# A change to a kernel

A Trainium2 kernel in Tile. Each change is traced through the code before it is run; then its result is given, and at the end why.

## The inputs

From the reference program:

~~~python
D_MODEL = 1024
BATCH = 1
SEQ = 256
DEPTH = 1
EPS = 1e-6
CONV_WIDTH = 4
N_BRANCHES = 3
GMLP_WIDTH = D_MODEL
GMLP_GROUPS = 8
GMLP_GROUP_DIM = GMLP_WIDTH // GMLP_GROUPS
GMLP_CHUNK = 128
LRU_WIDTH = D_MODEL
LRU_HEADS = 8
LRU_HEAD_DIM = LRU_WIDTH // LRU_HEADS
LRU_C = 8.0
SSD_WIDTH = D_MODEL
SSD_HEAD_DIM = 64
SSD_HEADS = SSD_WIDTH // SSD_HEAD_DIM
SSD_GROUPS = 4
SSD_HEADS_PER_GROUP = SSD_HEADS // SSD_GROUPS
SSD_STATE = 128
SSD_CHUNK = 128
SSD_CONV_DIM = SSD_WIDTH + 2 * SSD_GROUPS * SSD_STATE
MLP_HIDDEN = 4 * D_MODEL
GMLP_IN = 2 * GMLP_WIDTH
LRU_IN = 2 * LRU_WIDTH
SSD_IN = SSD_WIDTH + SSD_CONV_DIM + SSD_HEADS
GATE_IN = N_BRANCHES * D_MODEL
D_IN = GMLP_IN + LRU_IN + SSD_IN + GATE_IN
SPLIT_POINTS = (GMLP_IN,
                GMLP_IN + LRU_IN,
                GMLP_IN + LRU_IN + SSD_WIDTH,
                GMLP_IN + LRU_IN + SSD_WIDTH + SSD_CONV_DIM,
                GMLP_IN + LRU_IN + SSD_IN)
HEAD_DIM = 64
ATT_HEADS = 8
D_FF = 2816
def setup_inputs(seed=0):
    out = dict(first_inputs(seed))
    for name, value in second_inputs(seed + 1).items():
        if name != "x":
            out[name + "_2"] = value
    return out
def setup_inputs(seed=0):
    import zlib
    import numpy as np
    out = dict(_drawn_inputs(seed))
    spreads = {}
    factors = {'lru_b_r': 8.0,
     'lru_b_i': 6.653,
     'rwkv_w2_2': 2.798,
     'rwkv_k_k_2': 2.768,
     'rwkv_lnx_w_2': 3.679,
     'rwkv_lnx_b_2': 22.2,
     'ffn2_post_g_2': 3.543,
     'attn_out_g_2': 2.824,
     'rwkv_r_k_2': 2.892}
    for name, (base, spread) in spreads.items():
        noise = np.random.default_rng([zlib.crc32(name.encode()), seed]).standard_normal(out[name].shape)
        drawn = base * np.exp(spread * noise) if base else spread * noise
        out[name] = __import__('jax').numpy.asarray(drawn.astype(out[name].dtype))
    for name, factor in factors.items():
        out[name] = (out[name] * factor).astype(out[name].dtype)
    return out
~~~

## The kernel

This version passes the check below. Parts that the changes do not touch are left out, as marked.

~~~python
import numpy as np
from contextlib import ExitStack
import concourse.bass as bass
import concourse.tile as tile
from concourse import mybir
from concourse.masks import make_identity
from concourse._compat import with_exitstack
F = mybir.dt.float32
R = mybir.dt.float32r
I32 = mybir.dt.int32
AF = mybir.ActivationFunctionType
OP = mybir.AluOpType
# ... lines 13 to 19 stand in the diff
        self.nc = nc = tc.nc
        pool = lambda name, bufs: ctx.enter_context(tc.tile_pool(name=name, bufs=bufs))
        self.wrawp = pool("wraw", wraw)
        self.wspp = pool("wsp", wsp)
        self.cp = pool("cp", 1)
        self.bp = pool("bp", slots)
        self.sp = pool("sp", 1)
        self.dp = ctx.enter_context(tc.tile_pool(name="dp", bufs=1, space=bass.MemoryType.DRAM))
        self.ps = ctx.enter_context(tc.tile_pool(name="ps", bufs=4, space=bass.MemoryType.PSUM))
        self.n = 0
        self.chunks, self.loaded, self.taken, self.ahead, self.loading = [], [], 0, 1, iter(())
        self.ident = self.const([P, P], "ident")
        make_identity(nc, self.ident)
        self.neghalf = self.const([P, 8], "neghalf")
        nc.gpsimd.memset(self.neghalf, -0.5)
    def const(self, shape, name, dtype=F):
        return self.cp.tile(shape, dtype, name=name)
    def psum(self, name="b", tag="b"):
        self.n += 1
        return self.ps.tile([P, 512], F, tag=tag, name=f"{name}_{self.n}")
    def m4(self, shape, name, dtype=F):
        self.n += 1
        return self.bp.tile(shape, dtype, tag="m4", name=f"{name}_{self.n}")
    def m2(self, shape, name, dtype=F):
        self.n += 1
        return self.sp.tile(shape, dtype, tag="m2", name=f"{name}_{self.n}", bufs=8)
    def m1(self, shape, name, dtype=F):
        self.n += 1
        return self.sp.tile(shape, dtype, tag="m1", name=f"{name}_{self.n}", bufs=7)
    def sm(self, shape, name, dtype=F):
        self.n += 1
        return self.sp.tile(shape, dtype, tag="sm", name=f"{name}_{self.n}", bufs=16)
    def fpair(self, name, dtype=F):
        return [self.m4([P, 4, S], f"{name}{i}", dtype) for i in range(2)]
    def fhl(self, name):
        return self.fpair(name + "h", R), self.fpair(name + "l", R)
    def plan(self, chunks):
        self.chunks += chunks
    def take(self, *spec):
        if self.taken == len(self.chunks):
            self.chunks.append(spec)
        want = self.chunks[self.taken]
        assert want[0].tensor.name == spec[0].tensor.name and want[1:5] == spec[1:5], (want, spec)
        self.taken += 1
        while len(self.loaded) < min(self.taken + self.ahead, len(self.chunks)):
            self.load()
        self.finish()
        out, self.loaded[self.taken - 1] = self.loaded[self.taken - 1], None
        return out
    def load(self):
        self.finish()
        out = []
        self.loading = self.wstream(out, *self.chunks[len(self.loaded)])
        self.loaded.append(out)
        next(self.loading)
    def step(self):
        next(self.loading, None)
# ... lines 77 to 83 stand in the diff
        raw = self.wrawp.tile([P, kt, ncol], F, tag="raw", name=f"raw_{n}")
# ... lines 85 to 97 stand in the diff
        nc = self.nc
        wh, wl = w
        xh, xl = x
        for k in range(8):
            a = wh[:, k, :m]
            bh, bl = xh[k // 4][:, k % 4, :], xl[k // 4][:, k % 4, :]
            nc.tensor.matmul(out, a, bh, start=k == 0, stop=False)
            nc.tensor.matmul(out, a, bl, start=False, stop=False)
            nc.tensor.matmul(out, wl[:, k, :m], bh, start=False, stop=k == 7)
    def mm_t(self, out, ah, al, w, k, c0, n, start, stop):
        nc = self.nc
        wh, wl = w
        nc.tensor.matmul(out, ah, wh[:, k, c0:c0 + n], start=start, stop=False)
        nc.tensor.matmul(out, ah, wl[:, k, c0:c0 + n], start=False, stop=False)
        nc.tensor.matmul(out, al, wh[:, k, c0:c0 + n], start=False, stop=stop)
    def split(self, hi, lo, src, eng=None):
        nc = self.nc
        nc.scalar.activation(hi, src, AF.Copy)
# ... lines 116 to 122 stand in the diff
        for j in range(width // P):
            ps = self.psum("pf")[:, :S]
            self.mm_f(ps, units[j], x)
            yield j, ps
    def proj_f(self, w, c0, x, then, width=256):
        units = self.take(w, 0, 8, c0, width)
        ps = self.psum("pf")
        for j in range(width // P):
            self.mm_f(ps[:, j * S:(j + 1) * S], units[j], x)
        then(ps)
    def units_t(self, w, c0, x, out):
        xh, xl = x
        out += [self.psum("pt", "a") for _ in range(2)]
        for i in range(2):
            units = self.take(w, i * 512, 4, c0, 512)
            for u in range(2):
                for tok in range(2):
                    ts = slice(tok * P, (tok + 1) * P)
                    for k in (2 * u, 2 * u + 1):
                        self.mm_t(out[tok], xh[i][:, k, ts], xl[i][:, k, ts], units[u], k % 2, 0, 512,
                                  i == 0 and k == 0, i == 1 and k == 3)
                yield
    def proj_t(self, w, c0, x, then):
        ps = []
        for _ in self.units_t(w, c0, x, ps):
            pass
        for tok in range(2):
            then(ps[tok], tok)
    def junk(self, n):
        self.n += 1
        return self.sp.tile([P, n], mybir.dt.bfloat16, tag="m2", name=f"junk_{self.n}", bufs=8)
# ... lines 154 to 159 left out
    def sumsq(self, src, n=D):
        ss = self.sm([P, 1], "ss")
        self.nc.scalar.activation(self.junk(n), src, AF.Square, accum_out=ss)
        return ss
    def turned(self, src, q):
        tp = self.psum("tp")
        for i in range(4):
            self.nc.tensor.transpose(tp[:, i * P:(i + 1) * P], src[:, (q * 4 + i) * P:(q * 4 + i + 1) * P], self.ident)
        return tp
    def turned_split(self, tp, x, tok, q):
        ts = slice(tok * P, (tok + 1) * P)
        self.split(x[0][q][:, :, ts], x[1][q][:, :, ts], tp.rearrange("p (k t) -> p k t", t=P))
    def transposed(self, src, x, tok):
        for q in range(2):
            self.turned_split(self.turned(src, q), x, tok, q)
    def rstd2(self, ss):
        s = self.sm([P, 1], "s1")
        self.nc.vector.tensor_tensor(s, ss[:, 0:1], ss[:, 1:2], op=OP.add)
        return self.rstd_of(s, D, 1e-6)
    def squares(self, src):
        ss = self.sm([P, 2], "ss")
        for c in range(2):
            self.nc.scalar.activation(self.junk(512), src[c], AF.Square, accum_out=ss[:, c:c + 1])
            yield ss
    def scaled_x(self, h, r, gain, x, tok):
        xn = self.m4([P, D], "xn")
        tps = []
        for q in range(2):
            qs = slice(q * 512, (q + 1) * 512)
            self.nc.vector.scalar_tensor_tensor(xn[:, qs], h[:, qs], r, gain[:, qs], op0=OP.mult, op1=OP.mult)
            tps.append(self.turned(xn, q))
# ... lines 191 to 194 left out
    def norm_x(self, h, gain, x, tok):
        for ss in self.squares([h[:, :512], h[:, 512:]]):
            yield
        r = self.rstd2(ss)
        yield
        yield from self.scaled_x(h, r, gain, x, tok)
    def norm_f(self, h, gain):
        x = self.fhl("x")
        for tok in range(2):
            for _ in self.norm_x(h[tok], gain, x, tok):
                pass
        return x
    def added(self, h, acc, post=None, factor=1.0):
        nc = self.nc
        if post is not None:
            for ss in self.squares(acc):
                yield
            r = self.rstd2(ss)
            yield
        for c in range(2):
            cs = slice(c * 512, (c + 1) * 512)
            if post is None:
                nc.vector.tensor_tensor(h[:, cs], acc[c], h[:, cs], op=OP.add)
            else:
                f = self.m2([P, 512], "f")
                nc.vector.scalar_tensor_tensor(f, acc[c], r, post[:, cs], op0=OP.mult, op1=OP.mult)
                if factor == 1.0:
                    nc.vector.tensor_tensor(h[:, cs], h[:, cs], f, op=OP.add)
# ... lines 223 to 313 stand in the diff
        n = sum(r for _, _, r in specs)
        ng = -(-n // P)
        out = pool.tile([P, ng * P], F, name=name)
        stage = self.m1([P, ng, P], "stage")
        nc.gpsimd.memset(stage, 0.0)
        cols = {}
        at = 0
        for key, vec, rows in specs:
            cols[key] = at
            r = 0
            while r < rows:
                g, p0 = divmod(at + r, P)
                m = min(rows - r, P - p0)
                nc.gpsimd.dma_start(stage[p0:p0 + m, g, :],
                                    bass.AP(tensor=vec.tensor, offset=vec.offset + r * P, ap=[[P, m], [1, P]]))
                r += m
            at += rows
        for g in range(ng):
            tp = self.psum("pp")
            nc.tensor.transpose(tp[:, :P], stage[:, g, :], self.ident)
            nc.vector.tensor_copy(out[:, g * P:(g + 1) * P], tp[:, :P])
        return out, cols
    def softplus(self, x, p, n):
        nc = self.nc
        f = lambda s: (self.m1 if n > 64 else self.sm)([p, n], "sp" + s)
        e, s, q, acc = (f(c) for c in "abcd")
        nc.scalar.activation(e, x, AF.Abs)
        nc.scalar.activation(e, e, AF.Exp, scale=-1.0)
# ... lines 342 to 345 left out
        nc.vector.tensor_scalar(acc, q, 1.0 / 17, None, op0=OP.mult)
        for d in (15, 13, 11, 9, 7, 5, 3):
            nc.vector.scalar_tensor_tensor(acc, acc, 1.0 / d, q, op0=OP.add, op1=OP.mult)
        nc.vector.scalar_tensor_tensor(acc, acc, 1.0, s, op0=OP.add, op1=OP.mult)
        nc.vector.tensor_scalar(x, x, 0.0, None, op0=OP.max)
        nc.vector.scalar_tensor_tensor(x, acc, 2.0, x, op0=OP.mult, op1=OP.add)
    def conv(self, ps, dst, fb, wcol, bcol, nb):
        nc = self.nc
        pr = self.par
        tap = lambda k: pr[:, wcol + k * nb + fb:wcol + k * nb + fb + 1]
        nc.scalar.activation(dst, ps, AF.Identity, scale=tap(3), bias=pr[:, bcol + fb:bcol + fb + 1])
# ... lines 357 to 366 stand in the diff
        specs = [("scw", a["ssd_conv_w"], 64), ("scb", a["ssd_conv_b"], 16), ("lcw", a["lru_conv_w"], 32),
                 ("lcb", a["lru_conv_b"], 8), ("br", a["lru_b_r"], 8), ("bi", a["lru_b_i"], 8),
                 ("lam", a["lru_lambda"], 8), ("bg", a["b_gate"], 24)]
        self.par, self.col = self.load_params(specs, "par1", self.b1)
        x = self.norm_f(h, gain)
        self.causal = self.b1.tile([P, P], F, name="causal")
        nc.gpsimd.memset(self.causal, 1.0)
        nc.gpsimd.affine_select(out=self.causal, in_=self.causal, compare_op=OP.is_ge, fill=0.0, base=0,
                                pattern=[[1, P]], channel_multiplier=-1)
        yc = self.ssd(a, x)
# ... lines 377 to 415 stand in the diff
        col = self.col
        w_in = a["w_in"]
        v512 = lambda t: t.rearrange("p (h d) -> p h d", d=64)
        dtw = self.m1([P, 8, 16], "dtw")
        dth = self.m1([P, 8, 16], "dth", R)
        dtl = self.m1([P, 8, 16], "dtl", R)
        nc.gpsimd.dma_start(dtw, w_in[:, 7168:7184].rearrange("(k p) n -> p k n", p=P))
        self.split(dth, dtl, dtw)
        dp = self.psum("dt")
        self.mm_f(dp[:16, :S], (dth, dtl), x, m=16)
# ... lines 426 to 428 left out
        dskip = self.b1.tile([P, 16], F, name="dskip")
        nc.gpsimd.dma_start(dskip, bass.AP(tensor=a["ssd_d"].tensor, offset=a["ssd_d"].offset, ap=[[0, P], [1, 16]]))
# ... lines 431 to 440 left out
        for c in range(2):
            cc = slice(c * P, (c + 1) * P)
            nc.vector.tensor_tensor_scan(cs[:, cc], ones, adt[:, cc], 0.0, op0=OP.mult, op1=OP.add)
        csd = self.dp.tile([16, S], F, name="csd")
        nc.gpsimd.dma_start(csd, cs)
        tp = self.psum("dtT")
        for i, src in enumerate((dt, cs)):
            for c in range(2):
                nc.tensor.transpose(tp[:, (i * 2 + c) * 16:(i * 2 + c + 1) * 16], src[:, c * P:(c + 1) * P],
                                    self.ident[:16, :16])
        dcT = self.b1.tile([P, 4, 16], F, name="dcT")
        nc.vector.tensor_copy(dcT, tp[:, :64].rearrange("p (a h) -> p a h", h=16))
        dtT, csT = dcT[:, 0:2], dcT[:, 2:4]
        ecs = self.b1.tile([P, 16], F, name="ecs")
        nc.scalar.activation(ecs, csT[:, 1], AF.Exp)
        def stream_xbc(dst, chunks):
            for ch in chunks:
                def then(ps):
                    d = dst[:, (2 * ch) % 4:(2 * ch) % 4 + 2]
                    for j in range(2):
                        self.conv(ps[:, j * S:(j + 1) * S], d[:, j], 2 * ch + j, col["scw"], col["scb"], 16)
                    nc.scalar.activation(d, d, AF.Silu)
                self.proj_f(w_in, 5120 + ch * 256, x, then)
# ... lines 464 to 467 left out
        bT = self.m2([P, 512], "bT")
        tp = self.psum("bt")
        for g in range(4):
            nc.tensor.transpose(tp[:, g * P:(g + 1) * P], bF[:, g, :P], self.ident)
# ... lines 472 to 474 left out
        for c in range(2):
# ... lines 476 to 482 left out
            for q in range(2):
# ... lines 484 to 489 left out
                for i in range(8):
                    hd = q * 8 + i
# ... lines 492 to 502 left out
        for q in range(2):
# ... lines 504 to 506 left out
            for c in range(2):
                tp = self.psum("xt")
# ... lines 509 to 558 left out
    def lru(self, a, x):
        nc = self.nc
        col, par, w_in = self.col, self.par, a["w_in"]
# ... lines 562 to 567 left out
        wg = [self.m4([P, 8, P], f"wri{i}") for i in range(2)]
# ... lines 569 to 571 left out
        for q in range(2):
# ... lines 573 to 585 left out
            for dst, i, b in ((rg, 0, "br"), (ig, 1, "bi")):
                for e in range(2):
                    ps = self.psum("ri")
                    for j in range(2):
                        hd = 4 * q + 2 * e + j
# ... lines 591 to 611 left out
    def gmlp(self, a, x):
        nc = self.nc
        w_in = a["w_in"]
# ... lines 615 to 621 left out
        for q in range(2):
            tp = self.psum("ws")
# ... lines 624 to 632 left out
        for c in range(2):
# ... lines 634 to 641 left out
            nc.vector.tensor_scalar(v[c], v[c], mv[:, 0:1], rs, op0=OP.subtract, op1=OP.mult)
            nc.vector.tensor_tensor(v[c], v[c], lng, op=OP.mult)
            nc.vector.tensor_tensor(v[c], v[c], lnb, op=OP.add)
            for q in range(2):
                mp = self.psum("mx")
                for i in range(4):
                    g = q * 4 + i
                    nc.tensor.matmul(mp[:, i * P:(i + 1) * P], v[c][:, g * P:(g + 1) * P], wsT[:, g], start=True, stop=True)
                nc.vector.tensor_tensor(mixed[q][:, :, c * P:(c + 1) * P], mp.rearrange("p (g t) -> p g t", t=P),
                                        bsv[:, q * 4:q * 4 + 4], op=OP.add)
        ya = self.fhl("ya")
        for q in range(2):
            u = self.m4([P, 4, S], "u")
            for ch in range(2):
                self.proj_f(w_in, (2 * q + ch) * 256, x, lambda ps: nc.scalar.activation(
                    u[:, 2 * ch:2 * ch + 2], ps.rearrange("p (k t) -> p k t", t=S), AF.Gelu_apprx_tanh))
            nc.vector.tensor_tensor(u, mixed[q], u, op=OP.mult)
            self.split(ya[0][q], ya[1][q], u)
        return ya
    def merge(self, a, x, branches):
        nc = self.nc
        col, par, w_in = self.col, self.par, a["w_in"]
        merged = self.fpair("merged")
        mg = self.fhl("mg")
        for n, (b, yy, nm) in enumerate(branches):
            gts = self.fpair("gate")
            for ch in range(4):
# ... lines 669 to 673 left out
                self.proj_f(w_in, 7184 + b * 1024 + ch * 256, x, gate_then)
            for ch in range(4):
                def branch_then(ps):
                    bs = slice(2 * ch % 4, 2 * ch % 4 + 2)
# ... lines 678 to 684 left out
                    if n == 2:
                        self.split(mg[0][ch // 2][:, bs], mg[1][ch // 2][:, bs], m)
                self.proj_f(a[nm], ch * 256, yy, branch_then)
        return mg
# ... lines 689 to 702 stand in the diff
            hv = h[:, c * 512:(c + 1) * 512]
            nc.scalar.activation(k.junk(512), hv, AF.Square, accum_out=ss[0][:, c:c + 1])
            nc.vector.tensor_tensor(hv, hv, self.gfin[:, c * 512:(c + 1) * 512], op=OP.mult)
            nc.scalar.activation(k.junk(512), hv, AF.Square, accum_out=ss[1][:, c:c + 1])
            yield
        t, r = k.sm([P, 2], "t"), k.sm([P, 2], "r")
        for i in range(2):
            nc.vector.tensor_tensor(t[:, i:i + 1], ss[i][:, 0:1], ss[i][:, 1:2], op=OP.add)
        nc.vector.tensor_scalar(t, t, 1.0 / D, None, op0=OP.mult)
        nc.vector.tensor_scalar(t[:, 0:1], t[:, 0:1], 1e-6, None, op0=OP.add)
        nc.vector.reciprocal(r[:, 0:1], t[:, 0:1])
        nc.vector.tensor_scalar(t[:, 1:2], t[:, 1:2], r[:, 0:1], 1e-6, op0=OP.mult, op1=OP.add)
        nc.gpsimd.tensor_tensor(r, t, k.neghalf[:, :2], op=OP.pow)
        both = k.sm([P, 1], "both")
# ... lines 717 to 723 stand in the diff
ORDER = """
rrrrrrr rr r rr rr r rr aaaa r aaaa a r aaaa rr a
r a r a r a r a a r a r a a r a a r a
# ... lines 727 to 729 left out
r o r o r o r o r o r o r o r o r r
"""
class Block2:
# ... lines 733 to 748 stand in the diff
                    next(gens[c], None)
# ... lines 750 to 777 stand in the diff
        qkv = yield from self.att_proj(a, x)
        yield from self.att_mix(a, qkv, mix)
    def att_proj(self, a, x):
        nc = self.nc
        w = a["w_in"]
        rope = self.m1([P, 2, 2, 64], "rope")
        nc.sync.dma_start(rope, a["rope"].rearrange("c (t p) d -> p c t d", p=P))
        self.identr = self.mt([P, P], "identr", R)
        nc.vector.tensor_copy(self.identr, self.ident)
        qkT = []
        for i in range(2):
            T = self.m4([P, 4, S], "qkT"[i:i + 1] + "T")
            qkT.append(T)
            def rope_of(ps, tok):
                p4 = ps.rearrange("p (h s d) -> p h s d", s=2, d=32)
                c = rope[:, 0, tok].rearrange("p (s d) -> p s d", d=32).unsqueeze(1).to_broadcast([P, 8, 2, 32])
                q = self.m2([P, 512], "rq")
                q4 = q.rearrange("p (h s d) -> p h s d", s=2, d=32)
                t = self.m2([P, 512], "rt")
# ... lines 797 to 803 left out
            def turn(i, q, tok):
                tp = self.psum("qt", "a")
                for b in range(4):
                    nc.tensor.transpose(tp[:, b * P:(b + 1) * P], q[:, b * P:(b + 1) * P], self.ident)
                nc.scalar.activation(qkT[i][:, :, tok * P:(tok + 1) * P], tp.rearrange("p (b t) -> p b t", t=P), AF.Copy,
                                     scale=0.125 if i == 0 else 1.0)
            ps = []
            for u, _ in enumerate(self.units_t(w, i * 512, x, ps)):
                yield
            if i == 1:
                for tok in range(2):
                    turn(0, rq[tok], tok)
                yield
            rq = [rope_of(ps[tok], tok) for tok in range(2)]
        ps = []
        for u, _ in enumerate(self.units_t(w, 1024, x, ps)):
            yield
        v = self.m4([P, 2, 512], "va")
        for tok in range(2):
            nc.scalar.activation(v[:, tok], ps[tok], AF.Copy)
        raw = self.m2([P, 2, S], "mraw")
        nc.sync.dma_start(raw, a["masks"].rearrange("(t p) d -> p t d", p=P))
        self.mk = self.m4([P, 2, 2, S], "mk", R)
        self.split(self.mk[:, 0], self.mk[:, 1], raw)
        for tok in range(2):
            turn(1, rq[tok], tok)
        yield
        return qkT, v
    def att_mix(self, a, qkv, mix):
# ... lines 833 to 836 left out
        nc.sync.dma_start(og, bass.AP(tensor=g.tensor, offset=g.offset, ap=[[0, P], [1, 512]]))
# ... lines 838 to 840 left out
        def scores(u):
# ... lines 842 to 857 left out
            for j in range(2):
                hd = 2 * (2 * bp + j) + e
                nc.scalar.activation(p[:, j], s3[:, j], AF.Exp, bias=mx[:, j:j + 1], accum_out=den[qt][:, hd:hd + 1])
            work[u] = p
        def turn(u):
            p = work[u]
            tp = self.psum("pT", "a")
            for j in range(2):
                for kt in range(2):
                    nc.tensor.transpose(tp[:, (2 * j + kt) * P:(2 * j + kt + 1) * P], p[:, j, kt * P:(kt + 1) * P], self.ident)
            pT = work[u] = self.m2([P, 2, 2, P], "pT")
            nc.scalar.activation(pT, tp.rearrange("p (j k t) -> p j k t", j=2, k=2), AF.Copy)
        def values(u):
            qt, bp, e = u // 4, u // 2 % 2, u % 2
            for j in range(2):
                hd = 2 * (2 * bp + j) + e
# ... lines 874 to 891 left out
        def given(qt, on):
# ... lines 893 to 895 left out
            tp = self.psum("oT", "a")
            for b in range(4):
                nc.tensor.transpose(tp[:, b * P:(b + 1) * P], on[:, b * P:(b + 1) * P], self.ident)
            ts = slice(qt * P, (qt + 1) * P)
            self.split(mix[0][0][:, :, ts], mix[1][0][:, :, ts], tp.rearrange("p (b t) -> p b t", t=P))
        on = [None, None]
# ... lines 902 to 916 left out
        on[1] = normed(1)
# ... lines 918 to 921 left out
        ps = self.psum("hs")
# ... lines 923 to 933 left out
    def rwkv(self, a, x, mix):
# ... lines 935 to 941 left out
        c0 = self.sm([P, 16], "c0")
        nc.vector.tensor_tensor(c0[:, :15], par[:, col["mp"]:col["mp"] + 15], par[:, col["mn"]:col["mn"] + 15], op=OP.add)
# ... lines 944 to 954 left out
            nc.gpsimd.tensor_scalar(rkh[:, b], masks["heads"], pc("rk", b), 0.5, op0=OP.mult, op1=OP.mult)
        def shift(ps, dst, fb):
            nc.scalar.activation(dst, ps, AF.Copy, scale=c0[:, fb:fb + 1])
            nc.vector.scalar_tensor_tensor(dst[:, 1:], ps[:, :S - 1], pc("mp", fb), dst[:, 1:], op0=OP.mult, op1=OP.add)
# ... lines 959 to 961 left out
        for j, ps in self.units_f(w, 1536 + 1536, x):
# ... lines 963 to 966 left out
        for _, ps in self.units_f(w, 1536 + 1792, x, 128):
# ... lines 968 to 995 left out
        for i, _ in enumerate(stream(0, r, 0)):
# ... lines 997 to 1003 left out
        for i, _ in enumerate(stream(0, r, 1)):
# ... lines 1005 to 1008 left out
        for q, ps in enumerate(self.to_heads(n8)):
# ... lines 1010 to 1021 left out
        def prep(d):
# ... lines 1023 to 1026 left out
                nc.vector.tensor_tensor_scan(cs[:, b, rv], masks["first"][d][:, rv], sig[d][:, b, rv], 0.0,
                                             op0=OP.mult, op1=OP.add)
# ... lines 1029 to 1032 left out
            last = CH - 1 if d == 0 else 0
# ... lines 1034 to 1072 left out
        for lo, hi, win in ((0, 1, lambda b: vc[:, b, :P]), (2, 3, lambda b: vc[:, b, P:]), (1, 2, lambda b: vc[:, b, CH:CH + P]),
                            (3, 0, lambda b: vx[:, b].rearrange("p o s -> p (o s)"))):
            tp = self.psum("vT")
# ... lines 1076 to 1107 left out
        MT = self.wspp.tile([P, 32, 32], F, tag="whi", name="MT")
        MO = [self.m2([P, 16, 32], f"MO{d}") for d in range(2)]
        def gramm(d):
            pv = PV[d] = self.m4([P, 4, NC, CH], f"PV{d}")
            for q in range(2):
# ... lines 1113 to 1115 left out
                for j in range(2):
                    for e in range(2):
                        es = slice(64 * e, 64 * e + 64)
                        ps = self.psum("gr")
                        tp = self.psum("bkT")
# ... lines 1121 to 1157 left out
        for step in range(NC):
# ... lines 1159 to 1234 left out
        for q, ps in enumerate(self.to_heads(n8)):
# ... lines 1236 to 1239 left out
    def rwkv_masks(self):
# ... lines 1241 to 1253 left out
        first = self.mt([P, S + 1], "first")
# ... lines 1255 to 1257 left out
        heads = self.mt([P, P], "heads")
# ... lines 1259 to 1268 left out
        tp = self.psum("hT")
# ... lines 1270 to 1274 left out
    def inverse(self, MT, MO):
        nc = self.nc
        flat = lambda t: t.rearrange("p a b -> p (a b)")
        up = self.m2([P, 16, 32], "up")
        nc.vector.transpose(flat(up), flat(MT[:, 16:]))
        nc.scalar.activation(MT[:, 16:], up, AF.Copy)
        N = self.wspp.tile([P, 32, 32], F, tag="wlo", name="N")
        nc.vector.transpose(N, MT.rearrange("p n f -> p f n"))
        X = self.wspp.tile([P, 32, 32], F, tag="whi", name="X")
        nc.gpsimd.memset(X, 0.0)
        nc.gpsimd.memset(flat(X)[:, ::33], 1.0)
        tmp = self.m1([P, 256], "tmp")
        for j in range(31):
            r, w = 31 - j, j + 1
            t = tmp[:, :r * w].rearrange("p (r w) -> p r w", w=w)
# ... lines 1290 to 1292 left out
        A, B = N, X
        nc.vector.transpose(A.rearrange("p n f -> p f n"), X)
        nc.vector.transpose(flat(B), flat(A))
# ... lines 1296 to 1298 left out
        half = lambda e, hb: slice(64 * e + 32 * hb, 64 * e + 32 * hb + 32)
        for d in range(2):
            sb, tb = (0, 1) if d == 0 else (1, 0)
            ns = slice(16 * d, 16 * d + 16)
            Y, Xd = ((A, B) if d == 0 else (B, A))
# ... lines 1304 to 1308 left out
            Z = self.m2([P, 16, 32], f"Zm{d}")
            for e in range(2):
                nc.scalar.activation(Z[half(e, tb)], ps[half(e, tb)], AF.Copy)
            XT = self.m4([P, 16, CH], f"XT{d}")
            out.append(XT)
            parts.append((sb, tb, Y, Z))
# ... lines 1315 to 1328 left out
class Whole(Core, Block1, Block2):
    pass
@with_exitstack
def tile_kernel(ctx, tc, a, out):
    nc = tc.nc
    k = Whole(ctx, tc, slots=26)
    h = [k.const([P, D], f"h{i}") for i in range(2)]
# ... lines 1336 to 1351 stand in the diff
    pos = np.arange(S, dtype=np.float32)
    inv = np.float32(10000.0) ** (-np.arange(0, 64, 2, dtype=np.float32) / np.float32(64))
    ang = pos[:, None] * inv[None]
# ... lines 1355 to 1360 left out
def kernel(**inputs):
    from concourse import bacc as _bacc
    from concourse import mybir as _mybir
    from concourse import tile as _tile
    from concourse.bass_utils import run_bass_kernel_spmd as _run
# ... lines 1366 to 1373 left out
    for name, v in arrays.items():
        key = f"in_{name}_dram"
        aps[name] = nc.dram_tensor(key, v.shape, _mybir.dt.from_np(v.dtype), kind="ExternalInput").ap()
        feed[key] = v
    out = nc.dram_tensor("out_0_dram", (S, D), _mybir.dt.float32, kind="ExternalOutput").ap()
# ... lines 1379 to 1381 left out
    return np.asarray(r.results[0]["out_0_dram"]).reshape(1, S, D)
~~~

## The check

Each version is built for the chip and then run in the instruction-level simulator with its race detector on. The run must end, and the outputs must be finite and agree with the reference within bounds. A version can fail by a data race, a semaphore race, a deadlock, NaN or inf, wrong values, a read of memory that it has not written, or a refusal by the build. The simulator fills memory that was never written with NaN and refuses most reads of bytes that still belong to an earlier tile. Tile gives a tile its slot at its first write; tiles of one tag take their slots in the order in which the code first writes them, while other ready work may be reordered; a deadlock over slots is found when the kernel is built.

## Change 1, to the kernel above

~~~diff
--- before.py
+++ after.py
@@ -13,7 +13,8 @@
 P = 128
 S = 256
 D = 1024
-AFTER = "dww 00000 000 00 11 01 w 1w01 111111"
+HEAD = (("t", "tp"), ("tmp", "tm"))
+BETWEEN = "dddd" + "A" + "wwwww" + "0000" + "wwwww" + "B" + "wwwwwwwwww" + "tttttttt" + "11" + "tt" + "11"
 class Core:
     def __init__(self, ctx, tc, slots=26, wraw=2, wsp=5):
         self.tc = tc
@@ -77,7 +78,7 @@
     def finish(self):
         for _ in self.loading:
             pass
-    def wstream(self, out, w, r0, kt, c0, ncol, low=None):
+    def wstream(self, out, w, r0, kt, c0, ncol, opts=""):
         nc = self.nc
         self.n += 1
         n = self.n
@@ -85,13 +86,18 @@
         nc.sync.dma_start(raw, w[r0:r0 + kt * P, c0:c0 + ncol].rearrange("(k p) n -> p k n", p=P))
         yield
         for j in range(kt * ncol // 1024):
-            src = raw[:, :, j * P:(j + 1) * P] if kt == 8 else raw[:, j * kt // 2:(j + 1) * kt // 2]
-            shp = [P, 8, P] if kt == 8 else [P, kt // 2, ncol]
-            hi = self.wspp.tile(shp, R, tag="whi", name=f"whi_{n}_{j}")
-            lo = self.wspp.tile(shp, R, tag="wlo", name=f"wlo_{n}_{j}")
+            if kt == 8 and "t" not in opts:
+                src, shp = raw[:, :, j * P:(j + 1) * P], [P, 8, P]
+            else:
+                rows = 1024 // ncol
+                src, shp = raw[:, j * rows:(j + 1) * rows], [P, rows, ncol]
+            if "m" in opts:
+                hi, lo = self.m4(shp, "whi", R), self.m4(shp, "wlo", R)
+            else:
+                hi, lo = [self.wspp.tile(shp, R, tag=f"w{t}", name=f"w{t}_{n}_{j}") for t in ("hi", "lo")]
             nc.scalar.activation(hi, src, AF.Copy)
             yield
-            (nc.gpsimd if low else nc.vector).tensor_tensor(lo, src, hi.bitcast(F), op=OP.subtract)
+            (nc.gpsimd if "p" in opts else nc.vector).tensor_tensor(lo, src, hi.bitcast(F), op=OP.subtract)
             out.append((hi, lo))
             yield
     def mm_f(self, out, w, x, m=P):
@@ -116,7 +122,7 @@
         (eng or nc.vector).tensor_tensor(lo, src, hi.bitcast(F), op=OP.subtract)
     def bcast(self, vec, n=D):
         g = self.m4([P, n], "gain")
-        self.nc.gpsimd.dma_start(g, bass.AP(tensor=vec.tensor, offset=vec.offset, ap=[[0, P], [1, n]]))
+        self.nc.sync.dma_start(g, bass.AP(tensor=vec.tensor, offset=vec.offset, ap=[[0, P], [1, n]]))
         return g
     def units_f(self, w, c0, x, width=256):
         units = self.take(w, 0, 8, c0, width)
@@ -223,91 +229,156 @@
                 else:
                     nc.vector.scalar_tensor_tensor(h[:, cs], f, factor, h[:, cs], op0=OP.mult, op1=OP.add)
             yield
-    def both(self, steps, order):
-        E = mybir.EngineType
-        with self.tc.manual_schedule(engines={E.DVE, E.Activation, E.Pool}):
-            for c in order:
-                if c == "w":
-                    self.step()
-                elif c == "d" and len(self.loaded) < len(self.chunks):
-                    self.load()
-                elif c in "01":
-                    next(steps[int(c)], None)
-            for s in steps:
-                for _ in s:
-                    pass
-    def ffn_loop(self, n, up, wd, then):
-        acc = [[self.psum("acc", "a") for _ in range(2)] for _ in range(2)]
-        def down(s, ah, al, d, tok):
-            ts = slice(tok * P, (tok + 1) * P)
-            for c in range(2):
-                for k in range(2):
-                    self.mm_t(acc[tok][c], ah[:, k, ts], al[:, k, ts], d[k], 0, c * 512, 512,
-                              s == 0 and k == 0, s == n - 1 and k == 1)
-        prev = None
-        for s in range(n):
-            ac = up(s)
-            ah = self.m2([P, 2, S], "ah", R)
-            al = self.m2([P, 2, S], "al", R)
-            self.split(ah.rearrange("p k t -> p (k t)"), al.rearrange("p k t -> p (k t)"), ac)
-            if prev:
-                d = self.take(wd, (s - 1) * 256, 2, 0, 1024)
-                if s < n - 1:
-                    for tok in range(2):
-                        down(*prev, d, tok)
-                else:
-                    self.ahead = 0
-                    last = [(*prev, d), (s, ah, al, self.take(wd, s * 256, 2, 0, 1024))]
-            prev = (s, ah, al)
-            if s == n - 4:
-                then.load()
-        for tok in range(2):
-            for t in last:
-                down(*t, tok)
-        then(acc)
-        self.ahead = 1
-    def ffn_plan(self, n, ups, wd):
+    def weights(self, n):
+        n += self.taken
+        while len(self.loaded) < min(n, len(self.chunks)):
+            self.load()
+            yield
+            for _ in self.loading:
+                yield
+    def between(self, after, acc, downs, head=None):
+        gens = {"0": after.steps(0, acc[0]), "1": after.steps(1, acc[1]), "d": downs, "w": self.weights(4)}
+        if head:
+            gens["t"], gens["u"] = head(after.x, 0), head(after.x, 1)
+        for c in BETWEEN.replace("A", "0" * after.pre_steps).replace("B", "1" * after.pre_steps):
+            next(gens.get(c, iter(())), None)
+        for c in "d01tu":
+            for _ in gens.get(c, ()):
+                pass
+class Ffn:
+    def __init__(self, core, ups, wd, n, head=2, keep=3):
+        self.k, self.ups, self.wd, self.n, self.groups, self.keep = core, ups, wd, n, head, keep
+        self.glu = len(ups) == 2
+        per = 1 if self.glu else 2
+        first = head * per
+        self.heads = [list(range(j * per, (j + 1) * per)) for j in range(head)]
+        seq = [("D", s) for s in range(first - 1)]
+        for s in range(first, n):
+            seq += [("U", s), ("D", s - 1)]
+        self.seq = seq + [("D", n - 1)]
+        self.act = {}
+        self.units = {}
+        self.turned = None
+    def up_chunk(self, j, i, opts):
+        w = self.ups[i % len(self.ups)]
+        return w, 0, 8, (j if self.glu else 2 * j + i) * 256, 256, opts
+    def plan(self):
         out = []
-        for s in range(n + 1):
-            if s < n:
-                out += [(w, 0, 8, s * 256, 256) for w in ups]
-            if s:
-                out.append((wd, (s - 1) * 256, 2, 0, 1024))
+        for j in range(self.groups):
+            out += [self.up_chunk(j, i, HEAD[j][i]) for i in range(2)]
+        for kind, s in self.seq:
+            if kind == "U":
+                out += [(w, 0, 8, s * 256, 256, "") for w in self.ups]
+            else:
+                out.append((self.wd, s * 256, 2, 0, 1024, "m" if s >= self.n - self.keep else ""))
         return out
-    def ffn2nd(self, x, wg, wu, wd, then, ff=2816):
-        nc = self.nc
-        n = ff // 256
-        def up(s):
-            g = self.take(wg, 0, 8, s * 256, 256)
-            u = self.take(wu, 0, 8, s * 256, 256)
-            pg = self.psum("pg")
-            pu = self.psum("pu")
+    def hidden(self, s):
+        t = self.act[s] = self.k.m4([P, 4, S], f"act{s}", R)
+        return t
+    def head(self, x, tok):
+        k, nc = self.k, self.k.nc
+        ts = slice(tok * P, (tok + 1) * P)
+        for j in range(self.groups):
+            ps = k.psum("hd")
+            for i in range(2):
+                if tok == 0:
+                    self.units[j, i] = k.take(*self.up_chunk(j, i, ""))
+                un = self.units[j, i]
+                for q in range(2):
+                    for c in range(4):
+                        k.mm_t(ps[:, i * 256:(i + 1) * 256], x[0][q][:, c, ts], x[1][q][:, c, ts], un[q], c, 0, 256,
+                               q == 0 and c == 0, q == 1 and c == 3)
+                    yield
+                    if i == 0 and q == 1:
+                        self.turn()
+            width = 256 * len(self.heads[j])
+            sg = k.m2([P, width], "sg")
+            if self.glu:
+                nc.scalar.activation(sg, ps[:, :256], AF.Silu)
+                nc.vector.tensor_tensor(sg, ps[:, 256:], sg, op=OP.mult)
+            else:
+                nc.scalar.activation(sg, ps, AF.Relu)
+                nc.gpsimd.tensor_tensor(sg, sg, sg, op=OP.mult)
+            self.turned = j, sg, width, tok
+            yield
+    def turn(self):
+        if self.turned is None:
+            return
+        k, nc = self.k, self.k.nc
+        j, sg, width, tok = self.turned
+        self.turned = None
+        ts = slice(tok * P, (tok + 1) * P)
+        tp = k.psum("ht")
+        for b in range(width // P):
+            nc.tensor.transpose(tp[:, b * P:(b + 1) * P], sg[:, b * P:(b + 1) * P], k.ident)
+        for i, s in enumerate(self.heads[j]):
+            t = self.hidden(s) if tok == 0 else self.act[s]
+            k.split(t[:, :2, ts], t[:, 2:, ts], tp[:, i * 256:(i + 1) * 256].rearrange("p (k t) -> p k t", t=P))
+    def up(self, s, x):
+        k, nc = self.k, self.k.nc
+        ps = []
+        for w in self.ups:
+            un = k.take(w, 0, 8, s * 256, 256)
+            p = k.psum("pu")
             for j in range(2):
-                self.mm_f(pg[:, j * S:(j + 1) * S], g[j], x)
-            for j in range(2):
-                self.mm_f(pu[:, j * S:(j + 1) * S], u[j], x)
-            sg = self.m2([P, 512], "sg")
-            nc.scalar.activation(sg, pg, AF.Silu)
-            nc.vector.tensor_tensor(sg, pu, sg, op=OP.mult)
-            return sg
-        self.ffn_loop(n, up, wd, then)
+                k.mm_f(p[:, j * S:(j + 1) * S], un[j], x)
+            ps.append(p)
+        sg = k.m2([P, 512], "sg")
+        if self.glu:
+            nc.scalar.activation(sg, ps[0], AF.Silu)
+            nc.vector.tensor_tensor(sg, ps[1], sg, op=OP.mult)
+        else:
+            nc.scalar.activation(sg, ps[0], AF.Relu)
+            nc.gpsimd.tensor_tensor(sg, sg, sg, op=OP.mult)
+        t = self.hidden(s)
+        k.split(t[:, :2].rearrange("p k t -> p (k t)"), t[:, 2:].rearrange("p k t -> p (k t)"), sg)
+    def down(self, s, d, tok):
+        ts = slice(tok * P, (tok + 1) * P)
+        a = self.act[s]
+        for c in range(2):
+            for k in range(2):
+                self.k.mm_t(self.acc[tok][c], a[:, k, ts], a[:, 2 + k, ts], d[k], 0, c * 512, 512,
+                            s == 0 and k == 0, s == self.n - 1 and k == 1)
+    def body(self, x, after):
+        k = self.k
+        k.ahead = 1
+        self.last = len(k.chunks)
+        self.acc = [[k.psum("acc", "a") for _ in range(2)] for _ in range(2)]
+        self.kept = []
+        for kind, s in self.seq:
+            if kind == "U":
+                self.up(s, x)
+                continue
+            if s == self.n - self.keep:
+                after.load()
+            if s >= self.n - self.keep - 1:
+                k.ahead = min(2, self.last - k.taken - 1)
+            d = k.take(self.wd, s * 256, 2, 0, 1024)
+            self.down(s, d, 0)
+            if s < self.n - self.keep:
+                self.down(s, d, 1)
+            else:
+                self.kept.append((s, d))
+            self.turn()
+    def tail(self):
+        for s, d in self.kept:
+            self.down(s, d, 1)
+            yield
 class Residual:
-    def __init__(self, core, h, post, factor, pre=None, plan=(), order=AFTER):
-        self.k, self.h, self.post, self.factor, self.pre, self.plan, self.order = core, h, post, factor, pre, plan, order
+    def __init__(self, core, h, post, factor=1.0, pre=None, plan=()):
+        self.k, self.h, self.post, self.factor, self.pre, self.plan = core, h, post, factor, pre, plan
+        self.pre_steps = 5 if post is None else 8
     def load(self):
-        self.k.plan(self.plan)
-        self.gpost = self.k.bcast(self.post)
+        k = self.k
+        k.plan(self.plan)
+        self.gpost = None if self.post is None else k.bcast(self.post)
         if self.pre is not None:
-            self.gpre, self.x = self.k.bcast(self.pre), self.k.fhl("x")
-    def __call__(self, acc):
+            self.gpre, self.x = k.bcast(self.pre), k.fhl("x")
+    def steps(self, tok, acc):
         k = self.k
-        def steps(tok):
-            yield from k.added(self.h[tok], acc[tok], self.gpost, self.factor)
-            if self.pre is not None:
-                yield from k.norm_x(self.h[tok], self.gpre, self.x, tok)
-        k.both([steps(i) for i in range(2)], self.order)
-AFTER_PLAIN = "dww 00 000 00 1 0 1 0 11 w w 11"
-AFTER_END = "dww 00 0 00 1 0 1 0 w w 1"
+        yield from k.added(self.h[tok], acc, self.gpost, self.factor)
+        if self.pre is not None:
+            yield from k.norm_x(self.h[tok], self.gpre, self.x, tok)
 class Block1:
     def load_params(self, specs, name, pool):
         nc = self.nc
@@ -357,10 +428,10 @@
         for k in (2, 1, 0):
             d = 3 - k
             nc.vector.scalar_tensor_tensor(dst[:, d:], ps[:, :S - d], tap(k), dst[:, d:], op0=OP.mult, op1=OP.add)
-    def block1(self, h, a):
+    def block1(self, h, a, nxt):
         with self.tc.tile_pool(name="b1p", bufs=1) as self.b1:
-            return self.block1_in(h, a)
-    def block1_in(self, h, a):
+            return self.block1_in(h, a, nxt)
+    def block1_in(self, h, a, nxt):
         nc, tc = self.nc, self.tc
         w_in = a["w_in"]
         gain = self.bcast(a["norm_mix_g"])
@@ -377,39 +448,29 @@
         yb = self.lru(a, x)
         ya = self.gmlp(a, x)
         mg = self.merge(a, x, ((2, yc, "w_branch_c"), (1, yb, "w_branch_b"), (0, ya, "w_branch_a")))
-        gmlp = self.bcast(a["norm_mlp_g"])
-        x = self.fhl("x")
-        self.plan([(a["w_out"], i * 512, 4, n * 512, 512) for i in range(2) for n in range(2)])
-        self.plan(self.ffn_plan(16, [a["w_mlp_up"]], a["w_mlp_down"]))
+        mlp = Ffn(self, [a["w_mlp_up"]], a["w_mlp_down"], 16)
+        self.plan([(a["w_out"], i * 512, 4, n * 512, 512, "m" if i else "") for i in range(2) for n in range(2)])
+        after = Residual(self, h, None, pre=a["norm_mlp_g"], plan=mlp.plan())
+        after.load()
         acc = [[self.psum("wo", "a") for _ in range(2)] for _ in range(2)]
-        for i in range(2):
-            units = []
-            for n in range(2):
-                self.ahead = 0 if i and n else 1
-                units.append(self.take(a["w_out"], i * 512, 4, n * 512, 512))
-            for tok in range(2):
-                ts = slice(tok * P, (tok + 1) * P)
+        units = {}
+        def products(tok):
+            ts = slice(tok * P, (tok + 1) * P)
+            for i in range(2):
                 for n in range(2):
+                    if tok == 0:
+                        self.ahead = 1 if i * n == 0 else 0
+                        units[i, n] = self.take(a["w_out"], i * 512, 4, n * 512, 512)
                     for k in range(4):
-                        self.mm_t(acc[tok][n], mg[0][i][:, k, ts], mg[1][i][:, k, ts], units[n][k // 2], k % 2, 0, 512,
+                        self.mm_t(acc[tok][n], mg[0][i][:, k, ts], mg[1][i][:, k, ts], units[i, n][k // 2], k % 2, 0, 512,
                                   i == 0 and k == 0, i == 1 and k == 3)
-        def after(tok):
-            yield from self.added(h[tok], acc[tok])
-            yield from self.norm_x(h[tok], gmlp, x, tok)
-        self.both([after(i) for i in range(2)], AFTER_PLAIN)
-        self.ahead = 1
-        def up(s):
-            u = self.take(a["w_mlp_up"], 0, 8, s * 256, 256)
-            pu = self.psum("pu")
-            for j in range(2):
-                self.mm_f(pu[:, j * S:(j + 1) * S], u[j], x)
-            sg = self.m2([P, 512], "sg")
-            nc.scalar.activation(sg, pu, AF.Relu)
-            nc.gpsimd.tensor_tensor(sg, sg, sg, op=OP.mult)
-            return sg
-        end = BlockEnd(self, h, a["final_norm_g"], a["ffn1_pre_g_2"],
-                       self.ffn_plan(11, [a["ffn1_w_gate_2"], a["ffn1_w_up_2"]], a["ffn1_w_down_2"]))
-        self.ffn_loop(16, up, a["w_mlp_down"], end)
+                    yield
+        for _ in products(0):
+            pass
+        self.between(after, acc, products(1), mlp.head)
+        end = BlockEnd(self, h, a["final_norm_g"], a["ffn1_pre_g_2"], nxt.plan())
+        mlp.body(after.x, end)
+        self.between(end, mlp.acc, mlp.tail(), nxt.head)
         return end.x
     def ssd(self, a, x):
         nc = self.nc
@@ -689,14 +750,13 @@
 class BlockEnd:
     def __init__(self, core, h, fin, pre, plan):
         self.k, self.h, self.fin, self.pre, self.plan = core, h, fin, pre, plan
+        self.pre_steps = 3
     def load(self):
         k = self.k
         k.plan(self.plan)
         self.gfin, self.gpre, self.x = k.bcast(self.fin), k.bcast(self.pre), k.fhl("x")
-    def __call__(self, acc):
-        self.k.both([self.steps(i, self.h[i], acc[i]) for i in range(2)], AFTER_END)
-    def steps(self, tok, h, acc):
-        k = self.k
+    def steps(self, tok, acc):
+        k, h = self.k, self.h[tok]
         nc = k.nc
         ss = [k.sm([P, 2], "ss") for _ in range(2)]
         for c, _ in enumerate(k.added(h, acc)):
@@ -717,7 +777,7 @@
         nc.vector.tensor_tensor(both, r[:, 0:1], r[:, 1:2], op=OP.mult)
         yield
         yield from k.scaled_x(h, both, self.gpre, self.x, tok)
-        nc.scalar.activation(h, h, AF.Copy, scale=r[:, 0:1])
+        nc.gpsimd.tensor_scalar(h, h, r[:, 0:1], None, op0=OP.mult)
 NEG = -1e30
 CH = 64
 NC = S // CH
@@ -733,16 +793,17 @@
     def mix_plan(self, w, wo):
         return [(w, 0, 8, c, n) for c, n in ((3072, 256), (3328, 128), (2048, 256), (2304, 256), (1536, 256), (1792, 256),
                                              (2560, 256), (2816, 256))] + [
-            (w, i * 512, 4, c, 512, 1) for c in (0, 512, 1024) for i in range(2)] + [
+            (w, i * 512, 4, c, 512, "p") for c in (0, 512, 1024) for i in range(2)] + [
             (wo, i * 512, 4, n * 512, 512) for i in range(2) for n in range(2)]
-    def mix2(self, x, a, then):
+    def mix2(self, x, a, after, nxt):
         w, wo = a["w_in"], a["w_out"]
-        with self.tc.tile_pool(name="mixp", bufs=1) as self.mp, self.tc.manual_schedule(engines={mybir.EngineType.PE}):
+        with self.tc.tile_pool(name="mixp", bufs=1) as self.mp:
+            self.ahead = 1
             mix = [[None, None], [None, None]]
             acc = [[None, None], [None, None]]
             rw = self.rwkv(a, x, mix)
             at = self.attention(a, x, mix)
-            out = self.w_out(wo, mix, acc, then)
+            out = self.w_out(wo, mix, acc, after)
             gens = dict(r=rw, a=at, o=out)
             for c in ORDER:
                 if c in gens:
@@ -750,28 +811,29 @@
             for g in (at, rw, out):
                 for _ in g:
                     pass
-    def w_out(self, w, mix, acc, then):
-        def products(i, n, tok, units):
-            ts = slice(tok * P, (tok + 1) * P)
-            if i == 0:
-                acc[tok][n] = self.psum("mo", "a")
-            for k in range(4):
-                self.mm_t(acc[tok][n], mix[0][i][:, k, ts], mix[1][i][:, k, ts], units[k // 2], k % 2, 0, 512,
-                          i == 0 and k == 0, i == 1 and k == 3)
-                yield
+        self.between(after, acc, self.w_out_last(mix, acc), nxt.head)
+    def products(self, i, n, tok, units, mix, acc):
+        ts = slice(tok * P, (tok + 1) * P)
+        if i == 0:
+            acc[tok][n] = self.psum("mo", "a")
+        for k in range(4):
+            self.mm_t(acc[tok][n], mix[0][i][:, k, ts], mix[1][i][:, k, ts], units[k // 2], k % 2, 0, 512,
+                      i == 0 and k == 0, i == 1 and k == 3)
+            yield
+    def w_out(self, w, mix, acc, after):
         for n in range(2):
             units = self.take(w, 0, 4, n * 512, 512)
             for tok in range(2):
-                yield from products(0, n, tok, units)
-        then.load()
-        units = [self.take(w, 512, 4, 0, 512)]
-        self.ahead = 0
-        units.append(self.take(w, 512, 4, 512, 512))
-        for tok in range(2):
-            for n in range(2):
-                yield from products(1, n, tok, units[n])
-        then(acc)
-        self.ahead = 1
+                yield from self.products(0, n, tok, units, mix, acc)
+        after.load()
+        self.last_units = []
+        for n in range(2):
+            self.ahead = 1 - n
+            self.last_units.append(self.take(w, 512, 4, n * 512, 512))
+            yield from self.products(1, n, 0, self.last_units[n], mix, acc)
+    def w_out_last(self, mix, acc):
+        for n in range(2):
+            yield from self.products(1, n, 1, self.last_units[n], mix, acc)
     def mt(self, shape, name, dtype=F):
         return self.mp.tile(shape, dtype, name=name)
     def attention(self, a, x, mix):
@@ -1336,16 +1398,21 @@
     x = a["x"]
     for i in range(2):
         nc.sync.dma_start(h[i], x[i * P:(i + 1) * P])
-    x = k.block1(h, a)
     b = {n[:-2]: v for n, v in a.items() if n.endswith("_2")}
     b["rope"], b["masks"] = a["rope"], a["masks"]
-    w = lambda i: [b[f"ffn{i}_{n}"] for n in ("w_gate", "w_up", "w_down")]
-    end1 = Residual(k, h, b["ffn1_post_g"], 0.5, b["mix_pre_g"], k.mix_plan(b["w_in"], b["w_out"]))
-    k.ffn2nd(x, *w(1), end1)
-    end2 = Residual(k, h, b["mix_post_g"], 1.0, b["ffn2_pre_g"], k.ffn_plan(11, w(2)[:2], w(2)[2]))
-    k.mix2(end1.x, b, end2)
-    end3 = Residual(k, h, b["ffn2_post_g"], 0.5)
-    k.ffn2nd(end2.x, *w(2), end3)
+    ffn = [Ffn(k, [b[f"ffn{i}_w_gate"], b[f"ffn{i}_w_up"]], b[f"ffn{i}_w_down"], 11) for i in (1, 2)]
+    with tc.manual_schedule(engines={mybir.EngineType.PE}):
+        x = k.block1(h, a, ffn[0])
+        end = Residual(k, h, b["ffn1_post_g"], 0.5, b["mix_pre_g"], k.mix_plan(b["w_in"], b["w_out"]))
+        ffn[0].body(x, end)
+        k.between(end, ffn[0].acc, ffn[0].tail())
+        x = end.x
+        end = Residual(k, h, b["mix_post_g"], 1.0, b["ffn2_pre_g"], ffn[1].plan())
+        k.mix2(x, b, end, ffn[1])
+        x = end.x
+        end = Residual(k, h, b["ffn2_post_g"], 0.5)
+        ffn[1].body(x, end)
+        k.between(end, ffn[1].acc, ffn[1].tail())
     for i in range(2):
         nc.sync.dma_start(out[i * P:(i + 1) * P], h[i])
 def shape_constants():
~~~

### Trace

1. Hunks in order:
   - Constants: `AFTER` goes; `HEAD` and `BETWEEN` come.
   - `wstream`: `low` becomes the string `opts`. "t" gives row-major units, "m" puts units in tag `m4`, "p" does the subtraction on gpsimd.
   - `bcast`: queue gpsimd becomes sync.
   - `both`, `ffn_loop`, `ffn_plan`, `ffn2nd` are replaced by `weights`, `between` and class `Ffn`. These touch tags `whi`/`wlo` (5 slots), `m4` (26), `m2` (8) and PSUM tags `a` and `b` (4 each).
   - `Residual` and `BlockEnd` become `steps` generators with `pre_steps`.
   - `block1`: w_out products are split by token, with part of the weights in `m4`.
   - `BlockEnd`: the last scaling of `h` moves to gpsimd.
   - `mix2`/`w_out`: token 1's last products move to `w_out_last`.
   - `tile_kernel`: `manual_schedule(engines={PE})` now covers everything.

2. `wstream` shapes. For 256 columns with "t", `rows = 1024 // 256 = 4`, so a unit is [P, 4, 256] and `8*256//1024 = 2` units cover rows 0–3 and 4–7. `head` reads `un[q]` at `c` 0–3 against `x[0][q][:, c, ts]`, which matches. For 1024 columns `rows = 1`, so units are [P, 1, 1024], equal to the old `kt // 2`. For 512 columns `rows = 2`, as before. The `want[1:5]` assert ignores `opts`, so `take` calls without them match the plan. Shapes close.

3. Engines. `hi` is float32r, 4 bytes, in SBUF. The gpsimd subtraction reads only SBUF, and so do the gpsimd square of `sg` and the gpsimd scaling of `h`. The Trainium skill's PSUM page bars GpSimd from PSUM, and none of these touches it. `bcast` on sync is a plain copy with no cast, which is legal there.

4. `weights(4)`. A 256-column chunk takes one step for `load` and its yield, then four from the rest of `wstream`. That is five, so each `wwwww` is one such chunk, and the 20 w's are four chunks. This agrees with two groups of two.

5. `block1`'s w_out. `products(tok)` yields once per (i, n), four times in all. `dddd` therefore finishes token 1 before any `0` or `1` step. The i=0 units (4) sit in `whi` and the i=1 units in `m4`. After `dddd` all are released and group 0 takes four of the five slots. This join closes.

6. `Ffn.body` for n=16. `first = 4`, and the sequence is D0, D1, D2, U4, D3, ..., U14, D13, U15, D14, D15. At the end `m4` holds x (4), act13–15 (3), three kept chunks of 4 tiles (12) and two gains: 21, below 26. `tail` yields three times, so `dddd` completes it and frees the 12 and the 3. Then come x 4, gains 2, `xn` up to 2, group 1 weights 8 and two acts, 18 in all. No shortage.

7. `body` for n=11. At s=7, `ahead = 2` loads D7, U9a and U9b: 6 units against 5 slots. Does this block? The sixth unit waits for D7's first unit, whose matmuls need only act7, that unit and `acc`. None of these needs the sixth unit. PE reaches them before U9. Closed.

8. First FFN to mixing. `weights(4)` loads chunks of widths 256, 128, 256, 256, so 7 units, with no consumer in `between`. The sixth `hi` write waits for a matmul in `rwkv`, which needs x of token 1. Those splits are later in the code, but only PE is under manual schedule, so other ready ACT and DVE work can pass the blocked write. No cycle.

9. Mixing to second FFN is the remaining join. `products` here is
`for k in range(4): self.mm_t(...); yield`, four yields per (i, n). `w_out_last` is
`for n in range(2): yield from self.products(1, n, 1, ...)`, eight yields. `BETWEEN` holds only `dddd`. So `dddd` issues n=0, k=0..3, and n=1 stays unissued until the closing `for c in "d01tu"`. Is anything using that remainder earlier?

10. Values. `B` becomes eight `1` steps. `added` calls `squares(acc)`, which reads `acc[1][1]` on its second trip, then `scalar_tensor_tensor(f, acc[c], r, ...)` reads it for c=1. At that code point `acc[1][1]` holds only its i=0 products. The four i=1, n=1 matmuls for token 1 come later, so their contribution never enters `h[1]`. Dependencies follow code order, so the reads wait for no i=1, n=1 product. That would be a fault if the kernel ran.

11. Slots. Name the `whi` tiles at this join L0a, L0b (n=0) and L1a, L1b (n=1). `w_out` takes both with `self.ahead = 1 - n`, and all four are still needed by `w_out_last`. Next in first-write order are the head's group 0 units. `HEAD[0]` is `("t", "tp")`, without "m", so they use `wspp` and are G0, G1 (gate) and G2, G3 (up). The five slots go:
   - L0a, L0b, L1a, L1b and G0 fill all five.
   - After `dddd`, L0a and L0b are free, so G1 and G2 take them.
   - G3 needs a sixth place. The candidates to leave are L1a, L1b, G0, G1 and G2.

12. Who frees one? L1a and L1b are freed only by the n=1 matmuls of step 9. G0–G2 are read again by `head(x, 1)`, the `u` generator, because `if tok == 0` takes the units and token 1 reuses `self.units[j, i]`. That generator runs last of all.

13. Who needs G3? Run `head(x, 0)` by t steps: t1 is i=0, q=0 (G0); t2 is i=0, q=1 (G1); t3 is i=1, q=0 (G2); t4 is i=1, q=1, which reads `un[1]` = G3. The string has `tttttttt` before the end, so t4's matmuls precede the n=1 matmuls in code.

14. Can PE pass over t4? `with tc.manual_schedule(engines={mybir.EngineType.PE})` encloses `k.mix2(...)` and the `between` inside it, so PE instructions keep the written order. The cycle is: t4's matmul waits for G3's write; that write waits for L1a's slot; the slot waits for the n=1 matmul; that matmul stands behind t4 on PE. Freedom on ACT and DVE does not help, since no other tile of the tag can leave.

15. Could L1a lie outside this pool? The mix plan entries `(wo, i * 512, 4, n * 512, 512)` carry no opts, so it is in `whi`. `Whole(ctx, tc, slots=26)` leaves `wsp=5`. Both are printed. The `wlo` tag has the same count and the same cycle.

16. Weighing. Steps 11–15 give a slot cycle in the second block's transition, independent of timing, which is found when the kernel is built. Step 10 gives a read of an unfinished sum in the same place, but only if the build succeeded, for instance if PE could be reordered. The other joins complete within their `d` steps. The forecast is a deadlock at build, with the early read of step 10 behind it.

Verdict before the run: it deadlocks (chance of passing: 3 in 100).

### Result

The version deadlocked.

~~~text
DeadlockException: Deadlock detected!
Tile whi_884_1_9928 (needed by I-9930, InstActivation from kernel.py::98) is waiting for a slot of tag 'whi' of pool 'wsp' (bufs=5); all of that tag's slots are held by whi_867_0_9824, whi_867_1_9828, whi_880_0_9897, whi_880_1_9901, whi_884_0_9924.
Tile raw_928_10246 (needed by I-10247, InstDMACopy from kernel.py::86) is waiting for a slot of tag 'raw' of pool 'wraw' (bufs=2); all of that tag's slots are held by raw_884_9922, raw_927_10236.
If the tiles on a line above must be live at the same time, raise bufs= for their tag or give some of them another tag.
  line 1446, in kernel: with _tile.TileContext(nc) as tc:
~~~

## Trying a fix

Steps 9 and 11-14 found it: whi_867 are L1a and L1b, whi_880 are G0 and G1, whi_884_0 is G2, and the waiting whi_884_1 is G3. The raw_928 line follows from it. `BETWEEN` must issue all eight yields of `w_out_last` first.

~~~diff
--- before.py
+++ after.py
@@ -15,5 +15,5 @@
 D = 1024
 HEAD = (("t", "tp"), ("tmp", "tm"))
-BETWEEN = "dddd" + "A" + "wwwww" + "0000" + "wwwww" + "B" + "wwwwwwwwww" + "tttttttt" + "11" + "tt" + "11"
+BETWEEN = "dddddddd" + "A" + "wwwww" + "0000" + "wwwww" + "B" + "wwwwwwwwww" + "tttttttt" + "11" + "tt" + "11"
 class Core:
     def __init__(self, ctx, tc, slots=26, wraw=2, wsp=5):
~~~

Eight d steps place the n=1 matmuls before t4 and before token 1 reads `acc[1][1]`, so L1a and L1b leave and G0 to G3 fit five slots; the partial sum of step 10 goes too. `products` with four yields and `tail` with three are merely exhausted earlier, so their order stays. The message shows no other cycle, but the simulator has not yet run this version, and a race or wrong value elsewhere may have been hidden. Chance of passing: 80 in 100.

The patched version passed the check.

The run confirms that the build completes and the check passes; the patched version was not run on a chip. The patch cures the fault and keeps the split by token. For the slots alone six yields would do: they free L1a, which suffices for G3. All eight are needed before `acc[1][1]` is read. No other printed place needs mending: the other `d` generators yield four or three times.

## Why change 1 failed

A slot passes on after the last use of the tile in it, and under `manual_schedule(engines={mybir.EngineType.PE})` no use on PE can move ahead of an earlier written one. The first is how Tile releases a slot; the second is read from the `manual_schedule` line, as the code behind it is not printed. The run bears both out. Before the change, `w_out` issued its last products in full before `then(acc)`, and no head weights were read between them.

On a chip. The build stops while the instructions are being ordered, so no program exists and nothing reaches a chip.

The trace in hindsight. The forecast was right by the right cause. Steps 9 and 11 to 14 decided it. Step 11's end state, L1a, L1b, G0, G1 and G2 held while G3 waits, is the message's list item by item.

Step 10 is false in one count: "The four i=1, n=1 matmuls for token 1". Each `mm_t` issues three matmuls, so there are 12. Its finding, that `acc[1][1]` is read too early, follows from the code but was not run alone. The patched version no longer has it, because the `d` steps now complete n=1.

Step 7 misplaces one load: `ahead` is still 1 when U8's second weight is taken, so that `take` already loads D7, and the `take` at s=7 loads only U9a and U9b. Its six units against five slots still stand.

The result bears out that PE could not pass t4. Step 8 rested on free reordering of ACT and DVE and partly on `rwkv` lines left out; the patched version, which builds and passes, supports it.

To carry over. When products are split into a generator driven by a step string, count its yields against the string, then list which slots the unissued remainder still holds before the next weights are read on an engine kept in written order. Check too that no step reads a result which the remainder has yet to complete.
